# A change to a kernel

A Trainium2 kernel in Tile. Each change is traced through the code before it is run; then its result is given, and at the end why.

## The inputs

From the reference program:

~~~python
D_MODEL = 1024
BATCH = 1
SEQ = 256
DEPTH = 2
N_BRANCH = 4
W_BRANCH = 256
NORM_EPS = 1e-6
S5_GROUP = 16
S5_GROUPS = W_BRANCH // S5_GROUP
S5_STATE = 64
ATT_HEADS = 4
ATT_DIM = W_BRANCH // ATT_HEADS
IDX_HEADS = 4
IDX_DIM = 32
TOPK_MAX = 256
Q_BLOCK = 128
ROPE_THETA = 10000.0
RG_BLOCKS = 4
RG_BDIM = W_BRANCH // RG_BLOCKS
RG_C = 8.0
CONV_WIDTH = 4
RW_HEADS = 4
RW_DIM = W_BRANCH // RW_HEADS
RW_DECAY_LORA = 32
RW_A_LORA = 32
RW_GATE_LORA = 64
RW_GN_EPS = 64e-5
RW_WIDTHS = (W_BRANCH, W_BRANCH, W_BRANCH, RW_DECAY_LORA, RW_A_LORA, RW_GATE_LORA)
RW_COLS = 3 * W_BRANCH + RW_DECAY_LORA + RW_A_LORA + RW_GATE_LORA
IN_WIDTHS = (W_BRANCH,
             W_BRANCH, W_BRANCH, W_BRANCH,
             IDX_HEADS * IDX_DIM, IDX_DIM, IDX_HEADS,
             W_BRANCH, W_BRANCH,
             RW_COLS)
D_IN = 6 * W_BRANCH + IDX_HEADS * IDX_DIM + IDX_DIM + IDX_HEADS + RW_COLS
N_EXPERTS = 16
N_GROUPS = 4
EXP_PER_GROUP = N_EXPERTS // N_GROUPS
TOP_K = 2
~~~

The reference program's inputs, by name, type and shape:

~~~text
x: float32 [1, 256, 1024]
c: float32 [1, 1024]
positions: int32 [1, 256]
ada_w: float32 [2, 1024, 6144]
ada_b: float32 [2, 6144]
mix_norm_g: float32 [2, 1024]
w_in: float32 [2, 1024, 2596]
gate_w: float32 [2, 1024, 4096]
gate_b: float32 [2, 4096]
branch_w: float32 [2, 4, 256, 1024]
out_w: float32 [2, 1024, 1024]
s5_lam_re: float32 [2, 16, 64]
s5_lam_im: float32 [2, 16, 64]
s5_log_step: float32 [2, 16]
s5_b_re: float32 [2, 16, 64, 16]
s5_b_im: float32 [2, 16, 64, 16]
s5_c_re: float32 [2, 16, 16, 64]
s5_c_im: float32 [2, 16, 16, 64]
s5_d: float32 [2, 256]
s5_glu_w: float32 [2, 256, 256]
s5_glu_b: float32 [2, 256]
rg_conv_w: float32 [2, 4, 256]
rg_conv_b: float32 [2, 256]
rg_wr: float32 [2, 4, 64, 64]
rg_br: float32 [2, 4, 64]
rg_wi: float32 [2, 4, 64, 64]
rg_bi: float32 [2, 4, 64]
rg_lam: float32 [2, 256]
rw_mu: float32 [2, 896]
rw_w0: float32 [2, 256]
rw_w_up: float32 [2, 32, 256]
rw_a0: float32 [2, 256]
rw_a_up: float32 [2, 32, 256]
rw_g_up: float32 [2, 64, 256]
rw_k_k: float32 [2, 256]
rw_k_a: float32 [2, 256]
rw_r_k: float32 [2, 4, 64]
rw_gn_w: float32 [2, 256]
rw_gn_b: float32 [2, 256]
ffn_norm_g: float32 [2, 1024]
router_w: float32 [1024, 16]
router_b: float32 [16]
exp_w1: float32 [2, 16, 1024, 512]
exp_w3: float32 [2, 16, 1024, 512]
exp_w2: float32 [2, 16, 512, 1024]
final_norm_g: float32 [1024]
~~~

## The kernel

This version passes the check below. Parts that the changes do not touch are left out, as marked.

~~~python
import math
from contextlib import ExitStack
import numpy as np
import concourse.bass as bass
import concourse.tile as tile
from concourse import mybir
from concourse.bass import ds
F32 = mybir.dt.float32
BF16 = mybir.dt.bfloat16
I32 = mybir.dt.int32
F32R = mybir.dt.float32r
AF = mybir.ActivationFunctionType
OP = mybir.AluOpType
AX = mybir.AxisListType
ET = mybir.EngineType
P = 128
L, D, T = 2, 1024, 256
W = 256
KT = D // P
NE, NPAIR, DE = 16, 8, 512
# ... lines 21 to 23 left out
KEEP = 1
# ... lines 25 to 27 left out
PSB = dict(acc=3, mx=2, rw=3)
# ... lines 29 to 53 left out
def flat(ap):
    n = len(ap.shape)
    if n == 2:
        return ap
    names = " ".join("abcd"[: n - 1])
    return ap.rearrange(f"p {names} -> p ({names})")
def bc(ap, shape):
    return ap.to_broadcast(list(shape))
class Pages:
    def __init__(self, pool, name, n):
        self.tiles = [pool.tile([P, 2048], F32, tag=f"{name}{i}", name=f"{name}{i}") for i in range(n)]
        self.free_pages = list(range(n))
        self.slots = []
        self.used = {}
        self.owner = {}
    def page(self):
        i = self.free_pages.pop(0)
        return i
    def take(self, shape, dt=F32):
        n = 1
        for d in shape[1:]:
            n *= d
        k = (n + 511) // 512
        if k > 2:
            i = self.page()
            raw, own = self.tiles[i][:, 0:n], (i, None)
        else:
            got = None
            if k == 1:
                if not self.slots:
                    i = self.page()
                    self.used[i] = 0
                    self.slots += [(i, j) for j in range(4)]
                got = self.slots.pop(0)
            else:
                for q in self.slots:
                    if q[1] % 2 == 0 and (q[0], q[1] + 1) in self.slots:
                        got = q
                        self.slots.remove(q)
                        self.slots.remove((q[0], q[1] + 1))
                        break
                if got is None:
                    i = self.page()
                    self.used[i] = 0
                    self.slots += [(i, j) for j in range(2, 4)]
                    got = (i, 0)
            i, j = got
            self.used[i] += k
            raw, own = self.tiles[i][:, 512 * j:512 * j + n], (i, (j, k))
        if dt != F32:
            raw = raw.bitcast(dt)
            assert raw.shape[1] == n
        ap = raw
        if len(shape) > 2:
            names = "abcde"[: len(shape) - 1]
            ap = raw.rearrange(f"p ({' '.join(names)}) -> p {' '.join(names)}", **dict(zip(names, shape[1:])))
        self.owner[id(ap)] = (ap, own)
        return ap
    def free(self, *aps):
        for ap in aps:
            _, (i, s) = self.owner.pop(id(ap))
            if s is None:
# ... lines 116 to 119 left out
            self.used[i] -= k
            if not self.used[i]:
                self.slots = [q for q in self.slots if q[0] != i]
                self.free_pages.append(i)
def _emit(ctx, tc, I, out):
    nc = tc.nc
    V, S, G, PE = nc.vector, nc.scalar, nc.gpsimd, nc.tensor
    const = ctx.enter_context(tc.tile_pool(name="const", bufs=1))
    small = ctx.enter_context(tc.tile_pool(name="small", bufs=2))
    psp = ctx.enter_context(tc.tile_pool(name="psp", bufs=1, space=bass.MemoryType.PSUM))
    hH, hL = (const.tile([P, 2048], F32R, tag=n, name=n) for n in ("h_hi", "h_lo"))
    R = Pages(const, "ring", NR)
    M = Pages(const, "page", NM)
# ... lines 133 to 135 left out
    def sm(tag, shape, dt=F32, bufs=2):
        uid[0] += 1
        return small.tile(list(shape), dt, tag=tag, name=f"{tag}_{uid[0]}", bufs=bufs)
    def wt(tag):
        uid[0] += 1
        return small.tile([P, 1024], F32R, tag=tag, name=f"{tag}_{uid[0]}", bufs=NW)
    def pt(tag, shape):
        uid[0] += 1
        return psp.tile(list(shape), F32, tag=tag, name=f"{tag}_{uid[0]}", bufs=PSB[tag])
    order, loaded = [], {}
    state = dict(next=0, wide=False)
# ... lines 147 to 162 left out
    for l in range(L):
# ... lines 164 to 175 left out
        for pr in range(NPAIR + 1):
            if pr < NPAIR:
                order.extend((("w13", l, pr, kt), I["w13"][l, pr, kt], 2048) for kt in range(KT))
            if pr:
                order.extend((("w2", l, pr - 1, ft), I["w2"][l, pr - 1, ft], 2048) for ft in range(4))
    def issue():
        key, src, n = order[state["next"]]
        if n is None:
            state["next"] += 1
# ... lines 185 to 188 left out
        pages = R if R.free_pages else M if state["wide"] and len(M.free_pages) > state["keep"] else None
        if pages is None:
            return False
        state["next"] += 1
# ... lines 193 to 196 left out
    def ahead():
        while state["next"] < len(order):
            key = order[state["next"]][0]
            if state["wide"] and key[0] not in ("br", "out", "w13", "w2", "gate", "ada"):
                state["wide"] = False
# ... lines 202 to 207 left out
    def done(*keys):
        for key in keys:
            t, pages = loaded.pop(key)
# ... lines 211 to 215 left out
    def row(name, n):
        return bass.AP(tensor=I[name].tensor, offset=I[name].offset, ap=[[0, P], [1, n]])
# ... lines 218 to 225 left out
    pos_i = ct("pos_i", [P, 2], I32)
    nc.scalar.dma_start(pos_i, I["pos"])
    freq = ct("freq", [P, 48])
    nc.scalar.dma_start(freq, row("freq", 48))
    rtb = ct("rtb", [P, NE])
    nc.scalar.dma_start(rtb, row("router_b", NE))
# ... lines 232 to 234 left out
    G.iota(rel, pattern=[[1, P]], base=0, channel_multiplier=-1, allow_small_or_imprecise_dtypes=True)
    identr = ct("identr", [P, P], F32R)
    V.tensor_scalar(identr, rel, 0.0, None, op0=OP.is_equal)
    ident = identr.bitcast(F32)
    before = ct("before", [P, P], BF16)
    V.tensor_scalar(before, rel, 0.0, None, op0=OP.is_gt)
# ... lines 241 to 247 left out
    slots, t = ct("slots", [P, 2 * P], BF16), M.take([P, 2 * P])
    G.iota(t, pattern=[[1, 2 * P]], base=0, channel_multiplier=0, allow_small_or_imprecise_dtypes=True)
    V.tensor_copy(slots, t)
    M.free(t)
    si, ti = M.take([P, 64], I32), M.take([P, 64], I32)
    G.iota(ti, pattern=[[1, 64]], base=0, channel_multiplier=0)
# ... lines 254 to 262 left out
    for k in range(6):
        V.tensor_scalar(ti, si, k, None, op0=OP.logical_shift_right)
        V.scalar_tensor_tensor(lev[:, k], ti, 1.0, m2[:, 0], op0=OP.is_equal, op1=OP.mult)
    M.free(si, ti)
    code16 = ct("code16", [P, NE])
    G.iota(code16, pattern=[[-1, NE]], base=NE, channel_multiplier=0, allow_small_or_imprecise_dtypes=True)
    ebase = ct("ebase", [P, NE])
    for e0, b_ in ((0, 32), (8, 96)):
        G.iota(ebase[:, e0:e0 + 8], pattern=[[P, 8]], base=b_, channel_multiplier=0, allow_small_or_imprecise_dtypes=True)
    tie = ct("tie", [P, 4, 4])
    V.memset(tie, 0.0)
    for i in range(1, 4):
        V.memset(tie[:, i, 0:i], -TINY)
    CW = math.exp(-0.5) / 4.0
    cw_c = ct("cw_c", [P, 1])
    V.memset(cw_c, CW)
    def rsqrt(o, a, shape, tag):
        i = sm(tag + "i", shape, I32)
        t = sm(tag + "t", shape)
        V.tensor_scalar(i, a.bitcast(I32), 1, None, op0=OP.logical_shift_right)
        V.tensor_scalar(i, i, -1.0, float(0x5F3759DF), op0=OP.mult, op1=OP.add)
        y = i.bitcast(F32)
        for k in range(3):
            V.tensor_tensor(t, y, y, OP.mult)
            V.scalar_tensor_tensor(t, t, -0.5, a, op0=OP.mult, op1=OP.mult)
# ... lines 288 to 293 stand in the diff
            m, e = math.frexp(v)
            q = math.ldexp(math.floor(m * 2 ** bits), e - bits)
            res.append(q)
            v -= q
        return res + [v]
    def sincos(sn, cs, ang, shape):
        tmp = M.take([P, 6 * shape[1]])
        n, y, y2, p, q, m = (tmp[:, shape[1] * k:shape[1] * k + shape[1]] for k in range(6))
        V.tensor_scalar(n, ang, 2.0 / math.pi, ROUND, op0=OP.mult, op1=OP.add)
        V.tensor_scalar(n, n, -ROUND, None, op0=OP.add)
        cur = ang
        for c in split_const(math.pi / 2, 8, 4):
            V.scalar_tensor_tensor(y, n, -c, cur, op0=OP.mult, op1=OP.add)
            cur = y
        V.tensor_tensor(y2, y, y, OP.mult)
        V.tensor_scalar(p, y2, -1.9515295891e-4, 8.3321608736e-3, op0=OP.mult, op1=OP.add)
        V.tensor_tensor(p, p, y2, OP.mult)
        V.scalar_tensor_tensor(p, p, -1.6666654611e-1, y2, op0=OP.add, op1=OP.mult)
        V.tensor_tensor(p, p, y, OP.mult)
        V.tensor_tensor(p, p, y, OP.add)
        V.tensor_scalar(q, y2, 2.443315711809948e-5, -1.388731625493765e-3, op0=OP.mult, op1=OP.add)
        V.tensor_tensor(q, q, y2, OP.mult)
        V.scalar_tensor_tensor(q, q, 4.166664568298827e-2, y2, op0=OP.add, op1=OP.mult)
        V.tensor_tensor(q, q, y2, OP.mult)
        V.scalar_tensor_tensor(q, y2, -0.5, q, op0=OP.mult, op1=OP.add)
        V.tensor_scalar(q, q, 1.0, None, op0=OP.add)
# ... lines 320 to 338 left out
    def exp_acc(o, a, shape):
        n, y, p, x_ = (sm(f"ex{k}", shape, F32, 1) for k in range(4))
        i = sm("exi", shape, I32, 1)
# ... lines 342 to 355 left out
        V.tensor_scalar(p, p, 1.0, None, op0=OP.add)
        V.tensor_scalar(n, n, 127.0, 8388608.0, op0=OP.add, op1=OP.mult)
# ... lines 358 to 361 left out
        V.tensor_scalar(o, q, 2.0, None, op0=OP.add)
# ... lines 363 to 370 left out
        V.tensor_scalar(s, s, 4.0, None, op0=OP.add)
# ... lines 372 to 375 left out
    S.activation(cth, cin, AF.Tanh, scale=0.5)
    V.scalar_tensor_tensor(cth, cth, 1.0, cin, op0=OP.add, op1=OP.mult)
# ... lines 378 to 382 left out
    def ada(l, g, kt):
        early = (l, g) in EARLY
        if kt == 0:
# ... lines 386 to 388 left out
            part[l, g] = b, pt("acc", [P, 512]) if early else M.take([P, 2048])
# ... lines 390 to 395 left out
        else:
            for j in range(4):
                js = slice(512 * j, 512 * j + 512)
                if kt == 0:
                    S.activation(p[:, js], w[:, js], AF.Copy, scale=csil[:, kt, 0:1])
# ... lines 401 to 403 left out
        if kt == KT - 1:
            if not early:
                a, p = p, pt("acc", [P, 512])
# ... lines 407 to 418 left out
    def ada_rows(o, r, j0):
        for j in range(2):
            p = pt("mx", [P, 512])
            q = slice(32 * (j0 + j), 32 * (j0 + j) + 1)
            PE.matmul(p, ones_f[q, :], r[q, :], start=True, stop=True)
            S.activation(o[:, 512 * j:512 * j + 512], p, AF.Copy, scale=0.5)
    def mod_values(l, g, r):
        o = ada_cols(r)
        if g < 2:
            sh = sm(f"shift{g}", [P, KT])
            V.tensor_copy(sh, flat(o[:, 2 * g:2 * g + 2, :]))
            mod[l, "shift", g] = sh
        if g != 1:
            sc = sm(f"scale{g}", [P, KT])
            j = 2 if g == 0 else 0
            V.scalar_tensor_tensor(sc, flat(o[:, j:j + 2, :]), 1.0, col(l, "mix_g" if g == 0 else "ffn_g", 0, 8),
                                   op0=OP.add, op1=OP.mult)
            mod[l, "scale", g // 2] = sc
        if g == 0:
            M.free(r)
        else:
            mod[l, "rows", g - 1] = r
        if g == 2:
            rs, t = sm("rtws", [P, KT, NE], F32, 1), M.take([P, KT, NE])
            V.tensor_tensor(rs, rtw, bc(mod[l, "scale", 1][:, :, None], [P, KT, NE]), OP.mult)
            V.tensor_tensor(t, rtw, bc(mod[l, "shift", 1][:, :, None], [P, KT, NE]), OP.mult)
            p = pt("mx", [P, NE])
            for kt in range(KT):
                PE.matmul(p, ones_f, t[:, kt], start=kt == 0, stop=kt == KT - 1)
            rb = sm("rtwb", [P, NE], F32, 1)
            V.tensor_copy(rb, p)
            M.free(t)
            mod[l, "router"] = rs, rb
    def gate_rows(l, i):
        r = mod[l, "rows", i]
        o = M.take([P, 2, 512])
        ada_rows(flat(o), r, 2 * i)
        M.free(r)
        return flat(o), o
    def squares(ss, x, a, f):
        q = M.take([P, 512])
# ... lines 460 to 469 stand in the diff
    def norms(x):
        ss = square_sums()
        for a in range(2):
            for f in range(2):
                squares(ss, x, a, f)
        return [rstd(ss, a) for a in range(2)]
    def modT(x, rs, sc, sh, put):
        def one(kt, o, p):
            if kt % 2:
                S.activation(o, p, AF.Identity, scale=sc[:, kt:kt + 1], bias=sh[:, kt:kt + 1])
            else:
                V.tensor_scalar(o, p, sc[:, kt:kt + 1], sh[:, kt:kt + 1], op0=OP.mult, op1=OP.add)
        xh = [[M.take([P, 512]) for f in range(2)] for a in range(2)]
        for a in range(2):
            S.activation(xh[a][0], x[:, a, 0:512], AF.Copy, scale=rs[a])
            V.tensor_scalar(xh[a][1], x[:, a, 512:D], rs[a], None, op0=OP.mult)
        for k2 in range(KT // 2):
            p = pt("mx", [P, 2, T])
            for a in range(2):
                for k in range(2):
                    f = 2 * k2 + k
                    PE.transpose(p[:, k, P * a:P * a + P], xh[a][f // 4][:, f % 4 * P:f % 4 * P + P], ident)
            put(k2, p, one)
            if k2 % 2:
                M.free(xh[0][k2 // 2], xh[1][k2 // 2])
    def halves(hi, lo, a):
        S.activation(hi, a, AF.Copy)
        V.tensor_tensor(lo, a, hi.bitcast(F32), OP.subtract)
    def modT_halves(x, rs, sc, sh):
        def put(k2, p, one):
# ... lines 500 to 502 left out
            halves(hH[:, 512 * k2:512 * k2 + 512], hL[:, 512 * k2:512 * k2 + 512], flat(t))
            M.free(t)
        modT(x, rs, sc, sh, put)
    def hs(h, kt, a=None):
        return h[:, T * kt:T * kt + T] if a is None else h[:, T * kt + P * a:T * kt + P * a + P]
# ... lines 508 to 515 left out
    def three(p, kt, wh, wl, first, last, a=None):
        for i, (w, h) in enumerate(((wh, hH), (wh, hL), (wl, hH))):
            x_ = hs(h, kt, a)
            f = dict(start=first and i == 0, stop=last and i == 2)
            if a is None:
# ... lines 521 to 523 left out
    def feat_steps(p, key, nb):
        n = nb * P
        for k0, hi, lo in chunks(key, n):
            for b in range(nb):
                for k in range(4):
                    q = slice(n * k + P * b, n * k + P * b + P)
# ... lines 530 to 532 left out
    def feat_mm(key, nb):
        p = pt("acc", [P, nb, T])
        for _ in feat_steps(p, key, nb):
            pass
# ... lines 537 to 551 left out
    def prep():
# ... lines 553 to 565 left out
        V.tensor_tensor(ang[:, 96:96 + NS], flat(lim), eo[:, 0:NS], OP.mult)
# ... lines 567 to 569 left out
        exp_acc(flat(s5r), flat(a), sh)
# ... lines 571 to 590 left out
        log1p_twice(flat(rgsp), eo[:, NS:ne], t1, t2)
        V.tensor_scalar(lam, lam, -2.0, 0.0, op0=OP.mult, op1=OP.max)
        V.tensor_tensor(flat(rgsp), flat(rgsp), lam, OP.add)
# ... lines 594 to 597 left out
    def s5_tables(l, tabs):
        cs, sn = M.take([P, 8, T]), M.take([P, 8, T])
        tt = M.take([P, 8, P])
        G.memset(cs[:, :, 0:1], 1.0)
        G.memset(sn[:, :, 0:1], 0.0)
        ec, es = cs5[:, l], sn5[:, l]
        n = 1
        while n < T:
            t1, sh = tt[:, :, 0:n], [P, 8, n]
            ecb, esb = bc(ec[:, :, None], sh), bc(es[:, :, None], sh)
            c0, s0, c1, s1 = cs[:, :, 0:n], sn[:, :, 0:n], cs[:, :, n:2 * n], sn[:, :, n:2 * n]
            G.tensor_tensor(t1, s0, esb, OP.mult)
            G.tensor_tensor(c1, c0, ecb, OP.mult)
            G.tensor_tensor(c1, c1, t1, OP.subtract)
            G.tensor_tensor(t1, c0, esb, OP.mult)
            G.tensor_tensor(s1, s0, ecb, OP.mult)
            G.tensor_tensor(s1, s1, t1, OP.add)
            if 2 * n < T:
                e2 = sm("s5e2", [P, 2, 8])
                t2 = sm("s5t2", [P, 8])
                G.tensor_tensor(t2, es, es, OP.mult)
                G.tensor_tensor(e2[:, 0], ec, ec, OP.mult)
                G.tensor_tensor(e2[:, 0], e2[:, 0], t2, OP.subtract)
                G.tensor_tensor(t2, ec, es, OP.mult)
                G.tensor_scalar(e2[:, 1], t2, 2.0, None, op0=OP.mult)
                ec, es = e2[:, 0], e2[:, 1]
            n *= 2
            yield
        M.free(tt)
        tabs += [cs, sn]
    B2, C8 = [P, 2, T], [P, 8, 64]
    def others(l, m, tabs, brs):
        dp = {}
        yield from dsa_in(l, dp)
        u, X, gt = M.take(B2), M.take(B2), M.take(B2)
        for b, o in enumerate((u, X, gt)):
            S.activation(o, feat_mm(("fm", l, b), 2), AF.Copy)
            yield
        state["fill"] = True
        yield from dsa(l, dp, brs)
        while not tabs:
            yield
        yield from s5(l, u, m, tabs, brs)
        yield from rglru(l, X, gt, m, brs)
    def idb(j):
        return ident[64 * j:64 * j + 64, 64 * j:64 * j + 64]
    def each(lhs, rhs):
        p = pt("rw", C8)
        for c in range(8):
            for j in range(2):
                q = slice(64 * j, 64 * j + 64)
                PE.matmul(p[q, c, :], lhs(q, c), rhs(q, c), start=True, stop=True)
        return p
    def rwkv(l, m, brs):
# ... lines 652 to 654 left out
        for b in range(4):
# ... lines 656 to 658 left out
            for h in range(nb):
                S.activation(z[:, h], p[:, h], AF.Copy, scale=mu1[:, 2 * b + h:2 * b + h + 1])
                S.activation(F[:, h], p[:, h], AF.Copy, scale=col(l, "mu", 2 * b + h))
# ... lines 662 to 669 left out
        S.activation(lt[32:64], lo[32:64], AF.Copy)
        S.activation(lt[64:128], lo[64:128], AF.Tanh, scale=0.5)
        S.activation(lt[64:128], lt[64:128], AF.Copy, scale=0.5, bias=0.5)
# ... lines 673 to 686 left out
        for h in range(2):
            S.activation(d[:, h], p[:, h], AF.Tanh, scale=0.5, bias=hb[:, h:h + 1])
        p = lora(32, 64)
        for h in range(2):
            S.activation(av[:, h], p[:, h], AF.Tanh, scale=0.5, bias=hb[:, 2 + h:3 + h])
        p = lora(64, 128)
        S.activation(g, p, AF.Copy)
        M.free(lt)
        yield
        S.activation(d, d, AF.Tanh, scale=CW, bias=cw_c)
        V.tensor_scalar(d, d, 1.0, None, op0=OP.add)
# ... lines 698 to 704 left out
        V.tensor_tensor_scan(flat(Pc), flat(d), flat(d1), 0.0, OP.mult, OP.add)
        M.free(d, d1)
        V.reciprocal(Pi, Pc)
        S.activation(av, av, AF.Copy, scale=0.5, bias=0.5)
        kk, sq = M.take(B2), M.take(B2)
        for h in range(2):
            S.activation(kk[:, h], k[:, h], AF.Copy, scale=col(l, "k_k", h))
# ... lines 712 to 720 left out
        rsqrt(rn, n2, [P, 8], "rk")
# ... lines 722 to 724 left out
        for a in range(2):
            for h in range(2):
                o = 4 * a + 2 * h
                PE.transpose(pb[:, h, P * a:P * a + P], flat(rb[:, o:o + 2]), ident)
# ... lines 729 to 732 left out
        for h in range(2):
            S.activation(kp[:, h], av[:, h], AF.Identity, scale=col(l, "k_a", h), bias=ka[:, h:h + 1])
# ... lines 735 to 741 left out
        be = M.take(C8)
        V.tensor_tensor(flat(be), flat(kk), flat(av), OP.mult)
# ... lines 744 to 753 left out
        PE.matmul(flat(pbo), blk1, flat(bo), start=True, stop=True)
        V.tensor_tensor(bo, v, pbo, OP.mult)
        yield
        def tok(src):
            p = each(lambda q, c: src[q, c, :], lambda q, c: idb(q.start // 64))
            o = M.take(C8)
            S.activation(o, p, AF.Copy)
            return o
        prods = []
        for src in (be, ke):
            o = M.take([P, 8, 2, 64])
            for h in range(2):
                p = pt("rw", [P, 4, 2, 64])
                for c in range(4):
                    for j in range(2):
                        q = slice(64 * j, 64 * j + 64)
                        PE.matmul(p[q, c], src[q, 4 * h + c, :], ar[q, 4 * h + c], start=True, stop=True)
                V.tensor_tensor(o[:, 4 * h:4 * h + 4].rearrange("p c m t -> p c (m t)"),
                                p.rearrange("p c m t -> p c (m t)"),
                                bc(flat(m2)[:, None, :], [P, 4, 128]), OP.mult)
# ... lines 774 to 797 left out
        for kx in range(1, 6):
# ... lines 799 to 803 left out
            S.activation(Wm, p, AF.Copy)
# ... lines 805 to 815 left out
        for c in range(4):
            its = [(4 * h + c, h, slice(64 * j, 64 * j + 64)) for h in range(2) for j in range(2)]
            p = pt("rw", [P, 2, 64])
            for i, h, q in its:
                if St is not None:
                    PE.matmul(p[q, h, :], ar[q, i, 0, :], St[q, h, :], start=True, stop=False)
                PE.matmul(p[q, h, :], AK[q, i, 0, :], v_t[q, i, :], start=St is None, stop=True)
            Rn = rus[:, 0]
            S.activation(Rn, p, AF.Copy, scale=-1.0)
# ... lines 825 to 829 left out
            S.activation(U, p, AF.Copy)
            yield
            S2 = None
            if c < 3:
# ... lines 834 to 839 left out
                if St is None:
# ... lines 841 to 845 left out
            for i, h, q in its:
                PE.matmul(p[q, h, :], AB[q, i, 1, :], U[q, h, :], start=True, stop=False)
                if St is not None:
                    PE.matmul(p[q, h, :], ar[q, i, 1, :], St[q, h, :], start=False, stop=False)
                PE.matmul(p[q, h, :], AK[q, i, 1, :], v_t[q, i, :], start=False, stop=True)
            S.activation(yr.rearrange("p (h c) t -> p h c t", h=2)[:, :, c, :], p, AF.Copy)
# ... lines 852 to 854 left out
        mean, var, rs = sm("rwmu", [P, 8]), sm("rwvar", [P, 8]), sm("rwrs", [P, 8])
# ... lines 856 to 862 left out
        rsqrt(rs, var, [P, 8], "rk")
        V.tensor_tensor(yr, yr, bc(rs[:, :, None], C8), OP.mult)
# ... lines 865 to 869 left out
        for h in range(2):
            S.activation(o[:, h], pv[:, h], AF.Identity, scale=col(l, "gn_w", h), bias=col(l, "gn_b", h))
# ... lines 872 to 874 left out
        brs[3] = o
    def dsa_in(l, o):
        vt = M.take([P, 2, W])
        iw = sm("dsiw", [P, 2, 4])
        z1 = [M.take([P, 8, 2, 32]) for _ in range(2)]
        z2 = [M.take([P, 5, 2, 16]) for _ in range(2)]
        for b, n in enumerate(TM):
            p = pt("acc", [P, 2, n])
# ... lines 883 to 887 left out
            for a in range(2):
                if b == 0:
                    S.activation(flat(z2[a]), p[:, a, 0:160], AF.Copy)
                    V.tensor_copy(iw[:, a], p[:, a, 160:164])
                elif b < 3:
                    S.activation(flat(z1[a][:, 4 * b - 4:4 * b]), p[:, a], AF.Copy)
            if b == 3:
                S.activation(vt, p, AF.Copy)
            yield
        o.update(vt=vt, iw=iw, z1=z1, z2=z2)
    def dsa(l, o, brs):
# ... lines 899 to 901 left out
        for a in range(2):
# ... lines 903 to 918 left out
            ta = slice(P * a, P * a + P)
            p = pt("mx", [P, 2, P])
            PE.transpose(p[:, 0, :], z2f[:, 0:128], ident)
            PE.transpose(p[:, 1, :], flat(ikr), ident)
            S.activation(iqT[:, ta], p[:, 0], AF.Copy)
            S.activation(ikT[:, ta], p[:, 1], AF.Copy)
# ... lines 925 to 928 left out
            S.activation(qT[:, :, ta], p[:, 0:2], AF.Copy)
            S.activation(kT[:, :, ta], p[:, 2:4], AF.Copy)
# ... lines 931 to 933 left out
        for a in range(2):
            n = P * (a + 1)
            ta = slice(P * a, P * a + P)
# ... lines 937 to 950 left out
            dg = slice(n - P, n)
            G.affine_select(sc[:, dg], sc[:, dg], pattern=[[-1, P]], base=0, channel_multiplier=1,
                            compare_op=OP.is_ge, fill=MASKED)
# ... lines 954 to 961 left out
            G.affine_select(s2[:, dg], s2[:, dg], pattern=[[-1, P]], base=0, channel_multiplier=1,
                            compare_op=OP.is_ge, fill=-BIG)
# ... lines 964 to 976 left out
            for i in range(4):
                S.activation(lf[:, i, :n], lf[:, i, :n], AF.Exp, scale=0.125, bias=mx[:, i:i + 1], accum_out=su[:, i:i + 1])
            V.reciprocal(su, su)
            for i in range(4):
                S.activation(lf[:, i, :n], lf[:, i, :n], AF.Copy, scale=su[:, i:i + 1])
            yield
            pts = []
            for b in range(a + 1):
# ... lines 985 to 988 left out
                S.activation(e, p, AF.Copy)
# ... lines 990 to 999 left out
            S.activation(o[:, :, ta], po, AF.Copy)
# ... lines 1001 to 1003 left out
        brs[1] = o
    def gelu2(o, y):
        q = M.take(B2)
        S.activation(q, y, AF.Square)
        S.activation(q, q, AF.Copy, scale=0.044715, bias=1.0)
        V.tensor_tensor(q, q, y, OP.mult)
        S.activation(q, q, AF.Tanh, scale=math.sqrt(2.0 / math.pi))
        V.scalar_tensor_tensor(o, q, 1.0, y, op0=OP.add, op1=OP.mult)
        M.free(q)
    def s5(l, u, m, tabs, brs):
        cs, sn = tabs
# ... lines 1015 to 1028 left out
        py = pt("mx", B2)
        for blk in range(2):
            ww = []
            for j in range(4 * blk, 4 * blk + 4):
                q = slice(32 * (j % 4), 32 * (j % 4) + 32)
# ... lines 1034 to 1038 left out
                z, z2, w = (M.take(B2) for _ in range(3))
# ... lines 1040 to 1074 left out
        for h in range(2):
            S.activation(o[:, h], pg[:, h], AF.Tanh, scale=0.25, bias=hb[:, h:h + 1])
        V.scalar_tensor_tensor(o, o, 1.0, g2, op0=OP.add, op1=OP.mult)
        V.tensor_scalar(o, o, 0.25, None, op0=OP.mult)
        M.free(g2, cs, sn)
        brs[0] = o
        yield
    def rglru(l, X, gt, m, brs):
        xc = M.take(B2)
        for h in range(2):
            S.activation(xc[:, h], X[:, h], AF.Identity, scale=col(l, "conv_w", 6 + h), bias=col(l, "conv_b", h))
# ... lines 1086 to 1091 left out
        for nm, o0 in (("rg_wr", 0), ("rg_wi", 2)):
            w = m(nm).rearrange("p (b c) -> p b c", b=2)
            p = pt("mx", B2)
            for b in range(2):
                for j in range(2):
                    q = slice(64 * j, 64 * j + 64)
                    PE.matmul(p[q, b, :], w[q, b, :], xc[q, b, :], start=True, stop=True)
            t = M.take(B2)
            for h in range(2):
                S.activation(t[:, h], p[:, h], AF.Tanh, scale=0.5, bias=rghb[:, l, o0 + h:o0 + h + 1])
# ... lines 1102 to 1104 left out
        for h in range(2):
            S.activation(tr[:, h], tr[:, h], AF.Tanh, scale=rgsp[:, l, h:h + 1], bias=rgsp[:, l, h:h + 1])
        Rr = M.take(B2)
        V.tensor_scalar(Rr, tr, 1.0, None, op0=OP.add)
# ... lines 1109 to 1111 left out
        V.scalar_tensor_tensor(xc, ti_, 1.0, xc, op0=OP.add, op1=OP.mult)
# ... lines 1113 to 1121 left out
        V.scalar_tensor_tensor(o, o, 0.5, g2, op0=OP.mult, op1=OP.mult)
        M.free(gt, g2)
        brs[2] = o
    s3 = [P, 2, NE]
    def fill(l, brs, mix):
        ts, gates, late = {}, 0, 1
        for key in fill_plan(l):
# ... lines 1129 to 1131 left out
            elif key[0] == "br":
                n = key[2]
                while brs[n] is None:
                    yield
                yield from merge(key, brs[n], ts, mix, gates == 16 and late)
                M.free(brs[n])
                late += gates == 16
            else:
                dp, n = key[2:]
                gates += 1
                while len(M.free_pages) < state["spare"] and not M.slots:
                    yield
                t = ts[n, dp] = M.take(B2)
                p = pt("acc", B2)
                yield from feat_steps(p, key, 2)
                for b in range(2):
                    i = 8 * n + 2 * dp + b
                    S.activation(t[:, b], p[:, b], AF.Tanh, scale=0.5, bias=hgb[:, l, i:i + 1])
    def merge(key, br, ts, mix, late):
# ... lines 1151 to 1154 left out
        for dp in range(4):
            p = pt("acc", B2)
# ... lines 1157 to 1170 left out
            t = ts.pop((key[2], dp))
# ... lines 1172 to 1178 left out
    def mix_halves(mix, dp):
        q = slice(512 * dp, 512 * dp + 512)
        halves(hH[:, q], hL[:, q], flat(mix[dp]))
        M.free(mix[dp])
    def out_proj(l, x):
        keys = [("out", l, k2) for k2 in range(4)]
        gate1, g1 = gate_rows(l, 0)
        rs, rb = mod[l, "router"]
        lg = sm("molg", s3, F32, 1)
        banks, ends, ss, plg = {}, [M.take([P, D]) for _ in range(2)], sm("ss", [P, 2, 2]), pt("mx", [P, 2, NE])
# ... lines 1189 to 1193 left out
        def product(h, k2, tiles, wh, wl):
            for a in tiles:
                if k2 == 0:
                    banks[a, h] = pt("acc", [P, 512])
# ... lines 1198 to 1202 left out
        def add(a, h):
            xT, xh = M.take([P, 4, P]), ends[a]
            hs = slice(512 * h, 512 * h + 512)
# ... lines 1206 to 1209 left out
            S.activation(xh[:, hs], x[:, a, hs], AF.Square, accum_out=ss[:, h, a:a + 1])
# ... lines 1211 to 1214 left out
            for c in range(4):
                PE.matmul(plg[:, a], xT[:, c], rs[:, 4 * h + c], start=a + h + c == 0, stop=a + h + c == 5)
            M.free(xT)
        todo = [(h, k2, (0, 1)) for h in range(2) for k2 in range(4)]
        after = {4: [(add, 0, 0)], 5: [(add, 1, 0)]}
        nxt = halved(*todo[0][:2])
        for i, (h, k2, tiles) in enumerate(todo):
# ... lines 1222 to 1229 left out
        s0, r = ss[:, 0], sm("rstd", [P, 2])
        V.tensor_tensor(s0, s0, ss[:, 1], OP.add)
        V.tensor_scalar(s0, s0, 1.0 / D, 1e-6, op0=OP.mult, op1=OP.add)
        rsqrt(r, s0, [P, 2], "rs")
        for a in range(2):
            V.scalar_tensor_tensor(lg[:, a], plg[:, a], r[:, a:a + 1], rb, op0=OP.mult, op1=OP.add)
        S.activation(lg, lg, AF.Tanh, scale=0.5)
        for a, xh in enumerate(ends):
            q = slice(D * a, D * a + D)
            S.activation(hH[:, q], x[:, a], AF.Copy, scale=r[:, a:a + 1])
            S.activation(xh, x[:, a], AF.Copy, scale=r[:, a:a + 1])
# ... lines 1241 to 1251 left out
    def route(l, lg):
        sg, bi = sm("mosg", s3, F32, 1), sm("mobi", s3, F32, 1)
        V.tensor_scalar(sg, lg, 0.5, 0.5, op0=OP.mult, op1=OP.add)
# ... lines 1255 to 1260 left out
        V.tensor_reduce(flat(gs), pairs, AX.X, OP.max)
# ... lines 1262 to 1265 left out
        V.tensor_scalar(gh, flat(gr), 0.0, None, op0=OP.is_equal)
        oh = sm("mooh", [P, 2, 2, NE], F32, 1)
        ghb, g4 = bc(gh[:, :, None], [P, 8, 4]), [oh[:, i].rearrange("p a (g e) -> p (a g) e", e=4) for i in range(2)]
        mb = sm("momb", s3, BF16)
        V.scalar_tensor_tensor(mb.rearrange("p a (g e) -> p (a g) e", e=4), er, 1.0, ghb, op0=OP.is_le, op1=OP.mult)
        for i in range(2):
            V.scalar_tensor_tensor(g4[i], er, float(i), ghb, op0=OP.is_equal, op1=OP.mult)
# ... lines 1273 to 1284 left out
        sid, wts = sm("mosid", [P, 2, 2]), sm("mow", [P, 2, 2])
        V.tensor_tensor(t4, oh, bc(sl[:, None], sh4), OP.mult)
        V.tensor_reduce(sid, t4, AX.X, OP.add)
        cnt, sel = sm("mocnt", [P, NE], F32, 1), sm("mosel", [P, 3, NPAIR], F32, 1)
        regi = sm("moregi", [P, NPAIR + 1], I32)
        V.tensor_copy(cnt, pk[:, 2])
        V.tensor_scalar(sel[:, 0], cnt[:, 8:16], 32.0, None, op0=OP.is_gt)
        V.tensor_scalar(regi[:, 0:NPAIR], sel[:, 0], 1024.0, None, op0=OP.mult)
# ... lines 1293 to 1295 left out
        V.tensor_reduce(sel[:, 0, 0:1], flat(sel[:, 1:3]), AX.X, OP.max)
        V.tensor_copy(regi[:, NPAIR:NPAIR + 1], sel[:, 0, 0:1])
        dn, u4 = sm("modn", [P, 2], F32, 1), M.take([P, 2, 2, NE])
        V.tensor_tensor(u4, oh, bc(sg[:, None], sh4), OP.mult)
        V.tensor_reduce(wts, u4, AX.X, OP.add)
        M.free(u4)
        V.tensor_tensor(dn, wts[:, 0], wts[:, 1], OP.add)
        V.reciprocal(dn, dn)
        V.tensor_tensor(wts, wts, bc(dn[:, None, :], [P, 2, 2]), OP.mult)
        used, ok = sm("mowu", [P, 2, 2]), sm("mook", [P, 1])
        V.tensor_scalar(ok, sel[:, 0, 0:1], -1.0, 1.0, op0=OP.mult, op1=OP.add)
        V.tensor_scalar(used, wts, ok, None, op0=OP.mult)
        return oh, sid, wts, used, regi
    def swiglu(h1, h3):
        a, b = M.take([P, 512]), M.take([P, 512])
        S.activation(a, h1, AF.Tanh, scale=0.5)
        V.scalar_tensor_tensor(b, a, 1.0, h1, op0=OP.add, op1=OP.mult)
        V.tensor_tensor(b, b, h3, OP.mult)
        M.free(a)
        return b
    def turn(b, tag="rw"):
        p = pt(tag, [P, 4, P])
        for c in range(4):
            PE.transpose(p[:, c, :], b[:, P * c:P * c + P], ident)
        gT = M.take([P, 4, P])
        S.activation(gT, p, AF.Copy)
        M.free(b)
        return gT
    def gather(l, pp, sid, wts, o):
        sc, sh = mod[l, "scale", 1], mod[l, "shift", 1]
        both = wt("whi")
        oh, ohT = (both[:, o:o + 512].rearrange("p (a s) -> p a s", a=2) for o in (0, 512))
        sp = sid
        if pp:
            sp = sm("mosp", [P, 2, 2])
            V.tensor_scalar(sp, sid, -256.0 * pp, None, op0=OP.add)
        for a in range(2):
            V.tensor_scalar(oh[:, a], slots, sp[:, 0, a:a + 1], None, op0=OP.is_equal)
            V.scalar_tensor_tensor(oh[:, a], slots, sp[:, 1, a:a + 1], oh[:, a].bitcast(F32), op0=OP.is_equal, op1=OP.add)
        xg = o["xg"] = M.take([P, KT, 2 * P])
        for kt in range(KT):
            p = pt("mx", [P, 2 * P])
            for i, (a, h) in enumerate(((0, hH), (0, hL), (1, hH), (1, hL))):
                PE.matmul(p, h[:, D * a + P * kt:D * a + P * kt + P], oh[:, a], start=i == 0, stop=i == 3)
            if kt % 2:
                S.activation(xg[:, kt], p, AF.Identity, scale=sc[:, kt:kt + 1], bias=sh[:, kt:kt + 1])
            else:
                V.tensor_scalar(xg[:, kt], p, sc[:, kt:kt + 1], sh[:, kt:kt + 1], op0=OP.mult, op1=OP.add)
            yield
        cw, t = M.take([P, 2, 2 * P]), M.take([P, 2, 2 * P])
# ... lines 1346 to 1352 stand in the diff
            for a in range(2):
                PE.matmul(p[:, i, P * a:P * a + P], oh[:, a, P * i:P * i + P], identr, start=True, stop=True)
        S.activation(ohT, p, AF.Copy)
        p = pt("rw", [P, 2])
        for i in range(2):
            for a in range(2):
                PE.matmul(p[:, i:i + 1], cw[:, a, P * i:P * i + P], ones_f[:, 0:1], start=a == 0, stop=a == 1)
        V.tensor_copy(w, p)
        M.free(t, cw)
    def combine(x, oh, yh, yl, ss=None):
        for a in range(2):
            for f in range(2):
                fs = slice(512 * f, 512 * f + 512)
                p = pt("acc", [P, 512])
                for y in (yh, yl):
                    PE.matmul(p, oh[:, P * a:P * a + P], y[:, fs], start=y is yh, stop=y is yl)
# ... lines 1369 to 1375 stand in the diff
            steps = None
            if i == 0:
                o = packs[pp] = {}
                steps = gather(l, pp, sid, used, o)
            rv = nc.values_load(regi[0:1, pr:pr + 1], engines=[ET.PE], min_val=0, max_val=1024,
                                skip_runtime_bounds_check_because="it is 1024 times a comparison's result")
            offs = regs[pr] = (rv, 0, 0, 1024)
            hh = [pt("rw" if i else "acc", [P, 512]) for _ in range(2)]
            for kt in range(KT):
                if steps:
                    next(steps)
                xg = packs[pp]["xg"]
                w = get(("w13", l, pr, kt))
                for f in range(2):
                    for g in range(4):
                        PE.matmul(hh[f][32 * g:32 * g + 32, :], xg[:, kt, P * i + 32 * g:P * i + 32 * g + 32],
                                  w[:, ds(offs[g] + 512 * f, 512)], start=kt == 0, stop=kt == KT - 1)
                done(("w13", l, pr, kt))
            if steps:
# ... lines 1395 to 1400 stand in the diff
            gT = turn(hidden.pop(pr), "acc" if i else "rw")
            yp = [pt("mx", [P, 512]) for _ in range(2)]
            for ft in range(4):
                w = get(("w2", l, pr, ft))
                for f in range(2):
                    for g in range(4):
                        PE.matmul(yp[f][32 * g:32 * g + 32, :], gT[:, ft, 32 * g:32 * g + 32],
# ... lines 1408 to 1413 stand in the diff
                V.scalar_tensor_tensor(t, yp[f], o["w"][:, i:i + 1], gate2[:, fs], op0=OP.mult, op1=OP.mult)
                halves(yh[:, fs], yl[:, fs], t)
                M.free(t)
# ... lines 1417 to 1435 stand in the diff
        def put(k2, p, one):
            for k in range(2):
                one(2 * k2 + k, hT[:, 2 * k2 + k], p[:, k])
        modT(x, rs, mod[l, "scale", 1], mod[l, "shift", 1], put)
        comb, t = sm("decb", s3, F32, 1), sm("det", s3, F32, 1)
        for a in range(2):
            V.tensor_scalar(comb[:, a], oh[:, 0, a], wts[:, 0, a:a + 1], None, op0=OP.mult)
            V.scalar_tensor_tensor(comb[:, a], oh[:, 1, a], wts[:, 1, a:a + 1], comb[:, a], op0=OP.mult, op1=OP.add)
        code = sm("deco", [P, 1], F32, 1)
        V.memset(code, float(NE))
        with tc.For_i(0, NPAIR, 1) as it:
            for s_ in range(2):
                cc, oe, wc = sm("decc", [P, 1], F32, 1), sm("deoe", [P, NE], F32, 1), sm("dewc", [P, 2], F32, 1)
                V.tensor_scalar(cc, code, -8.0 * s_, None, op0=OP.add)
                V.tensor_scalar(oe, code16, cc, None, op0=OP.is_equal)
                V.tensor_tensor(t, comb, bc(oe[:, None, :], s3), OP.mult)
                V.tensor_reduce(wc, t, AX.X, OP.add)
                for a in range(2):
                    hh = [pt("acc", [P, 512]) for _ in range(2)]
                    for kt in range(KT):
                        w = M.take([P, 1024])
                        nc.sync.dma_start(w, I["w13"][l, ds(it, 1), kt, :, 1024 * s_:1024 * s_ + 1024].rearrange("o p c -> (o p) c"))
                        for f in range(2):
                            PE.matmul(hh[f], hT[:, kt, P * a:P * a + P], w[:, 512 * f:512 * f + 512],
                                      start=kt == 0, stop=kt == KT - 1)
                        M.free(w)
                    gT = turn(swiglu(hh[0], hh[1]))
                    yp = [pt("mx", [P, 512]) for _ in range(2)]
                    for ft in range(4):
                        w = M.take([P, 1024])
                        nc.sync.dma_start(w, I["w2"][l, ds(it, 1), ft, :, 1024 * s_:1024 * s_ + 1024].rearrange("o p c -> (o p) c"))
                        for f in range(2):
                            PE.matmul(yp[f], gT[:, ft], w[:, 512 * f:512 * f + 512], start=ft == 0, stop=ft == 3)
                        M.free(w)
                    M.free(gT)
                    for f in range(2):
                        y = M.take([P, 512])
                        fs = slice(512 * f, 512 * f + 512)
                        V.tensor_tensor(y, yp[f], gate2[:, fs], OP.mult)
                        V.scalar_tensor_tensor(x[:, a, fs], y, wc[:, a:a + 1], x[:, a, fs], op0=OP.mult, op1=OP.add)
                        M.free(y)
            V.tensor_scalar(code, code, -1.0, None, op0=OP.add)
# ... lines 1478 to 1483 stand in the diff
    for l in range(L):
        modT_halves(x, rs, mod[l, "scale", 0], mod[l, "shift", 0])
        def m(name):
            o, n = MAT[name]
# ... lines 1488 to 1495 stand in the diff
            steps += 1
# ... lines 1497 to 1503 stand in the diff
        state["wide"], state["keep"] = True, KEEP
        for _ in fl:
            pass
        done(("mats", l))
        for dp in range(4):
            mix_halves(mix, dp)
# ... lines 1510 to 1523 stand in the diff
    o = {}
    o["c"] = f("c").reshape(KT, P).T
    o["x"] = f("x").reshape(T, D)
    o["pos"] = f("positions").reshape(2, P).T
    o["ada_w"] = f("ada_w").reshape(L, KT, P, 3, 2048).transpose(0, 3, 1, 2, 4)
    o["ada_b"] = f("ada_b").reshape(L, 3, 4, 512)
    w = f("w_in")
    u, q, k, v, iq, ik, iw, rx, rg, rw = np.split(w, np.cumsum([256, 256, 256, 256, 128, 32, 4, 256, 256]), axis=-1)
    def feat(a, nb):
        n = a.shape[-1] // nb
        return a.reshape(L, KT, P, nb, n).transpose(0, 3, 2, 1, 4).reshape(L, nb, P, KT * n)
    rwp = np.zeros((L, 4, P, 2048), np.float32)
    rwp[:, :3] = feat(rw[..., :768], 3)
    rwp[:, 3, :, :1024] = feat(rw[..., 768:], 1)[:, 0]
    o["w_rw"] = rwp
    tm = np.zeros((L, 4, P, 2048), np.float32)
    for b, a in enumerate((np.concatenate([iq, ik, iw], axis=-1), q, k, v)):
        tm[:, b, :, :KT * a.shape[-1]] = feat(a, 1)[:, 0]
    o["w_tm"] = tm
    o["w_fm"] = np.stack([feat(a, 1)[:, 0] for a in (u, rx, rg)], axis=1)
    gw = f("gate_w").reshape(L, KT, P, 4, 4, 256)
    o["gate_w"] = gw.transpose(0, 4, 3, 2, 1, 5).reshape(L, 4, 4, P, 2048)
    o["branch_w"] = f("branch_w").reshape(L, 4, 2, P, D).transpose(0, 1, 3, 2, 4).reshape(L, 4, P, 2048)
    o["out_w"] = f("out_w").reshape(L, 4, 2, P, D).transpose(0, 1, 3, 2, 4).reshape(L, 4, P, 2048)
    w1 = f("exp_w1").reshape(L, 2, NPAIR, KT, P, DE)
    w3 = f("exp_w3").reshape(L, 2, NPAIR, KT, P, DE)
    o["w13"] = np.stack([w1, w3], axis=0).transpose(1, 3, 4, 5, 2, 0, 6).reshape(L, NPAIR, KT, P, 2048)
    o["w2"] = f("exp_w2").reshape(L, 2, NPAIR, 4, P, D).transpose(0, 2, 3, 4, 1, 5).reshape(L, NPAIR, 4, P, 2048)
    o["router_w"] = f("router_w").reshape(KT, P, NE).transpose(1, 0, 2)
    o["router_b"] = f("router_b")
    o["final_g"] = f("final_norm_g")
# ... lines 1555 to 1594 left out
def kernel(**inputs):
# ... lines 1596 to 1599 left out
    I = {k[3:]: nc.dram_tensor(k, a.shape, mybir.dt.from_np(a.dtype), kind="ExternalInput").ap() for k, a in arrays.items()}
    out = nc.dram_tensor("out", (T, D), F32, kind="ExternalOutput").ap()
# ... lines 1602 to 1604 left out
    return r.results[0]["out"].reshape(1, T, D)
~~~

## The check

Each version is built for the chip and then run in the instruction-level simulator with its race detector on. The run must end, and the outputs must be finite and agree with the reference within bounds. A version can fail by a data race, a semaphore race, a deadlock, NaN or inf, wrong values, a read of memory that it has not written, or a refusal by the build. The simulator fills memory that was never written with NaN and refuses most reads of bytes that still belong to an earlier tile. Tile gives a tile its slot at its first write; tiles of one tag take their slots in the order in which the code first writes them, while other ready work may be reordered; a deadlock over slots is found when the kernel is built.

## Change 1, to the kernel above

~~~diff
--- before.py
+++ after.py
@@ -288,6 +288,20 @@
             nx = o if k == 2 else sm(tag + f"y{k}", shape)
             V.scalar_tensor_tensor(nx, t, 1.5, y, op0=OP.add, op1=OP.mult)
             y = nx
+    def rsqrt1(o, a, tag):
+        i, t, h = sm(tag + "i", [P, 1], I32), sm(tag + "t", [P, 1]), sm(tag + "h", [P, 1])
+        V.tensor_scalar(i, a.bitcast(I32), 1, None, op0=OP.logical_shift_right)
+        V.tensor_scalar(h, a, -0.5, None, op0=OP.mult)
+        V.tensor_scalar(i, i, -1.0, float(0x5F3759DF), op0=OP.mult, op1=OP.add)
+        y = i.bitcast(F32)
+        for k in range(3):
+            V.tensor_scalar(t, y, y, h, op0=OP.mult, op1=OP.mult)
+            nx = o if k == 2 else sm(tag + f"y{k}", [P, 1])
+            V.scalar_tensor_tensor(nx, t, 1.5, y, op0=OP.add, op1=OP.mult)
+            y = nx
+    def mean_square(t, s0, s1, u):
+        V.tensor_scalar(u, s0, 1.0 / D, 1e-6, op0=OP.mult, op1=OP.add)
+        V.scalar_tensor_tensor(t, s1, 1.0 / D, u, op0=OP.mult, op1=OP.add)
     def split_const(v, bits, parts):
         res = []
         for k in range(parts - 1):
@@ -460,10 +474,9 @@
         S.activation(q, x[:, a, 512 * f:512 * f + 512], AF.Square, accum_out=ss[a][:, f:f + 1])
         M.free(q)
     def rstd(ss, a):
-        t, r = sm(f"ss1{a}", [P, 1]), sm(f"rstd{a}", [P, 1])
-        V.tensor_tensor(t, ss[a][:, 0:1], ss[a][:, 1:2], OP.add)
-        V.tensor_scalar(t, t, 1.0 / D, 1e-6, op0=OP.mult, op1=OP.add)
-        rsqrt(r, t, [P, 1], "rs1")
+        t, r, u = sm(f"ss1{a}", [P, 1]), sm(f"rstd{a}", [P, 1]), sm("ssu", [P, 1])
+        mean_square(t, ss[a][:, 0:1], ss[a][:, 1:2], u)
+        rsqrt1(r, t, "rs1")
         return r
     def square_sums():
         return [sm(f"ss{a}", [P, 2]) for a in range(2)]
@@ -1346,7 +1359,7 @@
         for a in range(2):
             V.tensor_scalar(t[:, a], slots, sp[:, 0, a:a + 1], wts[:, 0, a:a + 1], op0=OP.is_equal, op1=OP.mult)
             V.tensor_scalar(cw[:, a], slots, sp[:, 1, a:a + 1], wts[:, 1, a:a + 1], op0=OP.is_equal, op1=OP.mult)
-        G.tensor_tensor(cw, cw, t, OP.add)
+        V.tensor_tensor(cw, cw, t, OP.add)
         p, w = pt("rw", [P, 2, 2 * P]), sm("moslw", [P, 2])
         o.update(oh=ohT, w=w)
         for i in range(2):
@@ -1369,7 +1382,8 @@
                 V.tensor_tensor(x[:, a, fs], x[:, a, fs], p, OP.add)
                 if ss:
                     squares(ss, x, a, f)
-    def experts(l, x, oh, sid, wts, used, regi, gate2):
+    scaled = {}
+    def experts(l, x, oh, sid, wts, used, regi, gate2, beside):
         packs, regs, hidden, outs = {}, {}, {}, {}
         def first(pr):
             i, pp = pr % 2, pr // 2
@@ -1395,6 +1409,11 @@
                 next(steps, None)
             else:
                 M.free(xg)
+            if pr == NPAIR - 1:
+                ov = nc.values_load(regi[0:1, NPAIR:NPAIR + 1], min_val=0, max_val=1,
+                                    skip_runtime_bounds_check_because="it is a comparison's result")
+                with tc.If(ov > 0):
+                    dense(l, x, oh, wts, gate2)
             hidden[pr] = swiglu(hh[0], hh[1])
         def second(pr):
             i, o, offs = pr % 2, packs[pr // 2], regs.pop(pr)
@@ -1408,6 +1427,8 @@
                                   w[:, ds(offs[g] + 512 * f, 512)], start=ft == 0, stop=ft == 3)
                 done(("w2", l, pr, ft))
             M.free(gT)
+            if pr == NPAIR - 1:
+                combine(x, *outs.pop(pr - 1))
             yh, yl = wt("wlo"), wt("wlo")
             for f in range(2):
                 fs, t = slice(512 * f, 512 * f + 512), M.take([P, 512])
@@ -1417,19 +1438,31 @@
             outs[pr] = o["oh"][:, i], yh, yl
         first(0)
         for pr in range(NPAIR):
+            if pr == NPAIR - 4:
+                state["keep"] = KEEP + 3
+            if pr == NPAIR - 3:
+                for _ in beside:
+                    pass
+                if l + 1 == L:
+                    fin = scaled["g"] = flat(M.take([P, 2, 512]))
+                    nc.scalar.dma_start(fin, row("final_g", D))
             if pr + 1 < NPAIR:
                 first(pr + 1)
-            if pr:
-                combine(x, *outs.pop(pr - 1))
-            if pr == NPAIR - 1:
-                ov = nc.values_load(regi[0:1, NPAIR:NPAIR + 1], min_val=0, max_val=1,
-                                    skip_runtime_bounds_check_because="it is a comparison's result")
-                with tc.If(ov > 0):
-                    dense(l, x, oh, wts, gate2)
+                if pr:
+                    combine(x, *outs.pop(pr - 1))
             second(pr)
         ss = square_sums()
         combine(x, *outs.pop(NPAIR - 1), ss)
-        return [rstd(ss, a) for a in range(2)]
+        if l + 1 < L:
+            return [rstd(ss, a) for a in range(2)]
+        rs = [None] * 2
+        for a, n in ((0, 2), (1, 1)):
+            for f in range(n):
+                fs = slice(512 * f, 512 * f + 512)
+                scaled[a, f] = M.take([P, 512])
+                V.tensor_tensor(scaled[a, f], x[:, a, fs], fin[:, fs], OP.mult)
+            rs[a] = rstd(ss, a)
+        return rs
     def dense(l, x, oh, wts, gate2):
         rs = norms(x)
         hT = M.take([P, KT, T])
@@ -1478,6 +1511,7 @@
         M.free(hT)
     x = get(("x",))
     rs = norms(x)
+    tables = {l: [] for l in range(L)}
     for kt in range(KT):
         ada(0, 0, kt)
     prep()
@@ -1488,8 +1522,8 @@
             return get(("mats", l))[:, o:o + n]
         brs, mix = [None] * 4, {}
         state["fill"], state["spare"] = False, SPARE
-        tabs = []
-        chains = [rwkv(l, m, brs), others(l, m, tabs, brs), s5_tables(l, tabs)]
+        tabs = tables[l]
+        chains = [rwkv(l, m, brs), others(l, m, tabs, brs)] + ([] if tabs else [s5_tables(l, tabs)])
         fl = fill(l, brs, mix)
         steps = 0
         while chains:
@@ -1497,7 +1531,7 @@
             for c in list(chains):
                 if next(c, chains) is chains:
                     chains.remove(c)
-                if state["fill"] and len(chains) < 3:
+                if state["fill"] and tabs:
                     for _ in range(FILL[min(steps // 8, 6)]):
                         next(fl, None)
         state["spare"] = 0
@@ -1510,14 +1544,15 @@
         lg = out_proj(l, x)
         oh, sid, wts, used, regi = route(l, lg)
         gate2, g2 = gate_rows(l, 1)
-        rs = experts(l, x, oh, sid, wts, used, regi, gate2)
+        rs = experts(l, x, oh, sid, wts, used, regi, gate2, s5_tables(l + 1, tables[l + 1]) if l + 1 < L else ())
         M.free(g2)
-    fin = flat(M.take([P, 2, 512]))
-    nc.scalar.dma_start(fin, row("final_g", D))
     for a in range(2):
         for f in range(2):
             fs = slice(512 * f, 512 * f + 512)
-            V.scalar_tensor_tensor(x[:, a, fs], x[:, a, fs], rs[a], fin[:, fs], op0=OP.mult, op1=OP.mult)
+            if a and f:
+                V.scalar_tensor_tensor(x[:, a, fs], x[:, a, fs], rs[a], scaled["g"][:, fs], op0=OP.mult, op1=OP.mult)
+            else:
+                S.activation(x[:, a, fs], scaled[a, f], AF.Copy, scale=rs[a])
             nc.sync.dma_start(out[P * a:P * a + P, fs], x[:, a, fs])
 def layout(i):
     f = lambda n: np.asarray(i[n])
~~~

### Trace

1. The hunks in order.
- `rsqrt1` and `mean_square`: new helpers on `[P, 1]`; `small` tags `i`, `t`, `h`, `y0`, `y1` under prefix `rs1`.
- `rstd`: now calls them; new tag `ssu`, same outputs `ss1{a}` and `rstd{a}`.
- `gather`: the add of `cw` and `t` moves from GpSimd to VectorE.
- `scaled` dict, and `experts` gains the argument `beside`.
- `first(7)`: `values_load`, `tc.If` and `dense` now stand before `swiglu`, with two `rw` banks live.
- `second(7)`: `combine` of pair 6 moves to after the `yp` matmuls.
- Pair loop: `keep` becomes 4 at pr 4; at pr 5 `beside` is drained or `final_g` is loaded; the old `combine` and `dense` places go.
- Tail of `experts`: last layer takes three `[P, 512]` slots and returns `rs`.
- `tables` per layer; chains and the fill condition change.
- Final loop: three quarters on ScalarE, one on VectorE.

2. `rsqrt1` by hand. `i` holds the bits shifted right by one, then `-i + 0x5F3759DF`, as `rsqrt` does. `h = -0.5*a`. At k=0, `t = (y*y)*h`, then `nx = (t+1.5)*y` goes to `y0`; k=1 writes `y1`; k=2 writes `o`. That is the same Newton step. `V.tensor_scalar(t, y, y, h, ...)` takes two pointer scalars. The Trainium skill (VectorE page on scalar operands) requires them to share a dtype: `y` is the int tile bitcast to F32 and `h` is F32. Both are written earlier in the function. Same-engine read-after-write of a statistic needs a wait, and Tile emits it from its tracked accesses. Closed.

3. `mean_square`: `u = s0/1024 + 1e-6`, `t = s1/1024 + u`, equal to the old value up to rounding. `ss[a]` columns 0 and 1 are both written by `squares` with f=0 and f=1 before `rstd`. Tags `ssu` and `rs1h` have two buffers and short lives: consecutive calls a=0 and a=1 never hold more than one past its last read. Growth is 128 bytes per partition; a total cannot be formed.

4. `V.tensor_tensor(cw, cw, t, OP.add)`: both inputs are SBUF, full partitions, same start quadrant, and exact in-place. `cw` and `t` were written by VectorE just above. Legal.

5. `dense` in `first(7)`. Does the wrong `x` reach it? It now runs before the combines of pairs 5, 6 and 7. `used = wts*ok`, with `ok = 1 - flag`, so whenever the branch is taken the packed weights `o["w"]` are zero and each combine adds zero. `norms(x)` therefore sees the same `x` in either place, and later combines add zero onto the dense result. When not taken, nothing changes. `combine` and `dense` both write `x` through tracked accesses. Closed.

6. PSUM during that `If`. `PSB` gives acc 3, mx 2, rw 3. `hh = [pt("rw" if i else "acc", ...)]` with i=1 holds two `rw` banks until `swiglu(hh[0], hh[1])` after the branch. Inside: `hh` takes acc 2 of 3; `modT` and `yp` use mx, at most 2 live; `turn(swiglu(...))` uses default tag `rw`, one tile at a time. Who holds the third `rw` bank? The previous users were in `first(6)`: the `[P, 2, 256]` tile, read by `S.activation(ohT, p, ...)`, and the `[P, 2]` tile, read by `V.tensor_copy(w, p)`. Both end before. `second(5)` turned in `acc`. So one bank is free.

7. Can the second `turn` in the loop ask for a bank still held by `hh`? Per iteration there are four turns, s_ 0 and 1 by a 0 and 1. Each is released by its `S.activation(gT, p, AF.Copy)`, inside the loop. Slots are taken from a free pool, so turn 2 takes the bank turn 1 gave back. A strict rotation would demand `hh[0]`'s bank and deadlock; the stated free-pool allocation closes this. It remains the narrowest place of the diff.

8. Pages for `dense`: `M.free(xg)` stands before it. Needs are `hT` one page, `xh` four slots, then `w` two slots and single slots. `keep` is 4 since pr 4, so prefetch leaves M pages alone unless more than four are free. The sizes `NM` and `NR` are left out, so an exact count cannot be formed; `dense` previously ran with `keep` at 1.

9. `combine` order. Trips: pr 0 runs `first(1)`, `second(0)`; pr 1 runs `first(2)`, combine 0, `second(1)`; pr 6 runs `first(7)`, combine 5, `second(6)`; pr 7 runs only `second(7)`, in which combine 6 comes before `yh, yl = wt("wlo"), wt("wlo")`. So when the new `wlo` pair is first written, the pair of outs[6] has its readers already earlier in program order, as in the old order. In `second(7)` the two `yp` banks are mx and combine takes acc, one after another; the `acc` tile of `turn` was copied out to `gT`. No circular wait. Then combine 7 follows. Every `outs` entry is popped exactly once.

10. `beside` at pr 5 in layer 0: `s5_tables(1, ...)` takes `cs`, `sn`, `tt`, each 2048 columns, three whole pages. At pr 4 `keep` becomes 4, then `first(5)` frees `xg` and twelve weight loads are consumed while prefetch may take an M page only above four. The margin of one page over three fits this purpose; the page count itself is left out. The operands `cs5[:, 1]`, `sn5[:, 1]` come from `prep()`, which runs once before the layer loop, so both layers are already there. All operations are GpSimd on SBUF, never PSUM. Tag `s5e2` keeps one previous tile live and `s5t2` none, both within two buffers.

11. Layer 1: `tabs = tables[1]` already holds two entries, so only two chains are made, and `while not tabs` passes at once. `s5` unpacks `cs, sn = tabs` and frees both by `M.free(g2, cs, sn)`; `owner` keys on the same views. Layer 0: `tabs` is empty, three chains, and `tabs += [cs, sn]` extends the same list object. The fill condition `state["fill"] and tabs` therefore opens when the tables finish in layer 0. In layer 1 it may open slightly earlier; `tt` is not held then, so page pressure is not greater from that source.

12. Last layer. `fin` is taken at pr 5 and loaded on the ACT queue. Its first reader is `V.tensor_tensor(scaled[a, f], x[:, a, fs], fin[:, fs], OP.mult)` after combine 7, with Tile's wait on the DMA. The loop `((0, 2), (1, 1))` makes keys (0,0), (0,1), (1,0). The final loop uses those three, and `if a and f` takes (1,1) through `scaled["g"]`. No key is missing. `x*g*rs` equals the old `x*rs*g`. `fin` is never freed, so its bytes are not reused.

13. `S.activation(x[:, a, fs], scaled[a, f], AF.Copy, scale=rs[a])` uses a `[P, 1]` scale, a form `modT` also has, and the skill's ScalarE page admits a per-partition pointer scale. The write of `x` follows the reads by the multiplication and `squares`, tracked, and the store `out` reads it afterwards. The store and writer cover the same 512 columns.

14. Weighing. No printed line gives a wrong value, an unwritten read or an illegal operand. The riskiest new access is the `rw` bank of `turn` in `dense` while `hh` of pair 7 is live; the third bank and the release by `S.activation(gT, p, AF.Copy)` close it. Second is page supply at pr 5 and in `dense`, guarded by `state["keep"] = KEEP + 3` but not countable. The forecast is a pass, with a slot deadlock or a page shortage as the remaining risk.

Verdict before the run: it passes the check (chance of passing: 75 in 100).

### Result

The version deadlocked.

~~~text
DeadlockException: Deadlock detected!
Tile rw_571_5460 (needed by I-5327, BassTileConditionalBlock from kernel.py::1415) is waiting for a slot of tag 'rw' of pool 'psp' (bufs=3); only 2 of that tag's slots are held (by rw_539_5249, rw_540_5250), but this control-flow block can't start until as many are free as its body uses.
If the tiles on a line above must be live at the same time, raise bufs= for their tag or give some of them another tag.
  line 1637, in kernel: with tile.TileContext(nc) as tc:
~~~

## Trying a fix

The conditional block at line 1415, which holds `dense`, needs tile `rw_571_5460`, but `rw_539_5249` and `rw_540_5250` hold two of the three `rw` slots. These are likely the pair `hh` of `first(7)`, where `i` is 1. The change placed `with tc.If(ov > 0):` before `hidden[pr] = swiglu(hh[0], hh[1])`, so their only release comes after the block. One slot is free, while this block must have its use of `rw`, at most `bufs`, free before it starts; its four default-tag `turn` calls evidently need more than one. The repair must remove that demand or free the two banks before the block. Moving `swiglu` up would free the banks, but would hold one more page slot across `dense`. Turning in `acc` keeps the placement; `first(6)`, `combine` 4 and `second(5)` have released their `acc` tiles earlier.

~~~diff
--- before.py
+++ after.py
@@ -1493,5 +1493,5 @@
                                       start=kt == 0, stop=kt == KT - 1)
                         M.free(w)
-                    gT = turn(swiglu(hh[0], hh[1]))
+                    gT = turn(swiglu(hh[0], hh[1]), "acc")
                     yp = [pt("mx", [P, 512]) for _ in range(2)]
                     for ft in range(4):
~~~

With this patch the body of `dense` takes no `rw` tile, so the two banks of pair 7 may stay live across it. Inside, `hh` and `turn` take at most three `acc` banks, and `swiglu` reads the first two before the next pair is written. No `acc` tile has its last reader after the block. Page counts stay as they were. The remaining risk is a second slot or page fault that the first one hid. Chance of passing: 82 in 100.

The patched version passed the check.

The run confirms that the version builds and passes the check once the `turn` in `dense` asks for `acc`. It does not show that the branch which holds `dense` was taken, and the patched version was not run on a chip. It cures the fault for the check: the body no longer asks for the tag that pair 7 holds, and `dense` keeps its new place. It gives up the spare `acc` bank beside `hh` inside the body. Moving `swiglu` before the `If` is another place, untested.

## Why change 1 failed

The rule that decides comes from the message: a conditional block starts only when as many slots of a tag are free as its body uses. Tiles whose reader must wait for the block cannot give theirs back in time, however briefly each tile inside lives. Before the change, the `If` followed the whole of `first` for the last pair, so `swiglu` had already read both banks.

On a chip. The build stops while the instructions are being ordered, so no program exists and nothing reaches a chip.

The trace in hindsight. Step 7 went wrong. It asked the right question and closed it with "Slots are taken from a free pool, so turn 2 takes the bank turn 1 gave back." That credits reuse inside the conditional as in straight code. Tile schedules an `If` as one discrete unit, so its needs are met before it starts, and step 6's "So one bank is free" was not enough. The printed lines gave the warning: two live `rw` tiles, `rw=3`, and a body that takes `rw` repeatedly while the reader of the live pair follows it. The exact entry rule is stated only by the message.

Step 14 named this as the riskiest place but repeated the same closing. Step 10 miscounted, though nothing turned on it: `tt = M.take([P, 8, P])` is 1024 columns, so the tables take two whole pages and two slots, not three pages. The page-supply doubt of steps 8 and 14 did not stop the patched version, which keeps those lines.

To carry over. When a Tile control-flow block stands where tiles are live whose readers follow it, count, for each tag of which the body uses no tile already live at entry, the slots its whole body uses, at most `bufs`, against those still free at entry, without crediting reuse inside the body.
